# A change to a kernel

A Trainium2 kernel in Tile for eight cores. Each change is traced through the code before it is run; then its result is given, and at the end why.

## The inputs

From the reference program:

~~~python
D_MODEL = 1024
BATCH = 1
SEQ = 1024
DEPTH = 1
DEC_BATCH = 1
DEC_SEQ = 256
PAST_LEN = 128
F32 = jnp.float32
HEAD_DIM = 64
MIX_WIDTH = D_MODEL
N_HEADS_A = MIX_WIDTH // (2 * HEAD_DIM)
WIDTH_A = N_HEADS_A * HEAD_DIM
N_HEADS_B = MIX_WIDTH // (2 * HEAD_DIM)
N_KV_B = N_HEADS_B // 4
WIDTH_B = N_HEADS_B * HEAD_DIM
KV_WIDTH_B = N_KV_B * HEAD_DIM
IN_COLS = 3 * WIDTH_A + WIDTH_B + 2 * KV_WIDTH_B
SPLITS = (WIDTH_A, 2 * WIDTH_A, 3 * WIDTH_A, 3 * WIDTH_A + WIDTH_B, 3 * WIDTH_A + WIDTH_B + KV_WIDTH_B)
DILATED_PATTERNS = ((128, 1), (512, 4), (2048, 16))
ROPE_THETA = 500000.0
ROPE_DIMS_A = HEAD_DIM // 4
AXIAL_THETA = 10000.0
GRID_W = 64
Q_BLOCK = 128
N_GROUPS = 4
EXPERTS_PER_GROUP = 8
N_EXPERTS = N_GROUPS * EXPERTS_PER_GROUP
TOP_K_IN_GROUP = 2
D_EXPERT = D_MODEL // 2
MOE_BLOCK = 128
EPS = 1e-6
NEG = -1e30
kernel_name = 'hybrid_dilated_axial_hmoe_encoder'
_drawn_inputs = setup_float32
def setup_float32(seed: int = 0) -> dict:
    key = jax.random.key(0)
    ks = jax.random.split(key, 26)
    D = D_MODEL
    nrm = jax.random.normal
    return {
        'x_prompt': nrm(ks[0], (BATCH, SEQ, D), F32),
        'x_sample': nrm(ks[1], (DEC_BATCH, DEC_SEQ, D), F32),
        'c_prompt': nrm(ks[2], (BATCH, D), F32),
        'c_sample': nrm(ks[3], (DEC_BATCH, D), F32),
        'ln1_g': 1.0 + 0.05 * nrm(ks[4], (DEPTH, D), F32),
        'ln2_g': 1.0 + 0.05 * nrm(ks[5], (DEPTH, D), F32),
        'w_ada': 0.5 * D ** -0.5 * nrm(ks[6], (DEPTH, D, 6 * D), F32),
        'b_ada': 0.02 * nrm(ks[7], (DEPTH, 6 * D), F32),
        'w_in': D ** -0.5 * nrm(ks[8], (DEPTH, D, IN_COLS), F32),
        'w_out': MIX_WIDTH ** -0.5 * nrm(ks[9], (DEPTH, MIX_WIDTH, D), F32),
        'qn_g': 1.0 + 0.05 * nrm(ks[10], (DEPTH, HEAD_DIM), F32),
        'kn_g': 1.0 + 0.05 * nrm(ks[11], (DEPTH, HEAD_DIM), F32),
        'on_a_g': 1.0 + 0.05 * nrm(ks[12], (DEPTH, WIDTH_A), F32),
        'on_b_g': 1.0 + 0.05 * nrm(ks[13], (DEPTH, WIDTH_B), F32),
        'w_rg': D ** -0.5 * nrm(ks[14], (DEPTH, D, N_GROUPS), F32),
        'b_rg': 0.01 * nrm(ks[15], (DEPTH, N_GROUPS), F32),
        'w_re': D ** -0.5 * nrm(ks[16], (DEPTH, D, N_EXPERTS), F32),
        'b_re': 0.01 * nrm(ks[17], (DEPTH, N_EXPERTS), F32),
        'w1': D ** -0.5 * nrm(ks[18], (DEPTH, N_EXPERTS, D, D_EXPERT), F32),
        'w3': D ** -0.5 * nrm(ks[19], (DEPTH, N_EXPERTS, D, D_EXPERT), F32),
        'w2': D_EXPERT ** -0.5 * nrm(ks[20], (DEPTH, N_EXPERTS, D_EXPERT, D), F32),
        'lnf_g': 1.0 + 0.05 * nrm(ks[21], (D,), F32),
        'w_adaf': 0.5 * D ** -0.5 * nrm(ks[22], (D, 2 * D), F32),
        'b_adaf': 0.02 * nrm(ks[23], (2 * D,), F32),
    }
def setup_float32(seed=0):
    import zlib
    import numpy as np
    out = dict(_drawn_inputs(seed))
    spreads = {}
    factors = {'ln1_g': 4.974,
     'ln2_g': 3.299,
     'qn_g': 8.0,
     'kn_g': 8.0,
     'on_a_g': 4.43,
     'on_b_g': 4.625,
     'b_rg': 37.895,
     'b_re': 8.0}
    for name, (base, spread) in spreads.items():
        noise = np.random.default_rng([zlib.crc32(name.encode()), seed]).standard_normal(out[name].shape)
        drawn = base * np.exp(spread * noise) if base else spread * noise
        out[name] = jnp.asarray(drawn.astype(out[name].dtype))
    for name, factor in factors.items():
        out[name] = (out[name] * factor).astype(out[name].dtype)
    return out
def setup_inputs():
    return {k: jnp.asarray(v).astype(jnp.bfloat16) for k, v in setup_float32(0).items()}
~~~

## The kernel

This version passes the check below. Parts that the changes do not touch are left out, as marked.

~~~python
import numpy as np
import concourse.bass as bass
from concourse import mybir
from concourse.kernels.custom_comms.mesh import (
    tile_mesh_allgather_device as mesh_ag,
    tile_mesh_alltoall_device as mesh_a2a,
)
from concourse.replica_groups import get_dma_mask_from_physical, logical_to_physical_core_id
from concourse.libnrt import PhysicalAddress
F32 = mybir.dt.float32
BF16 = mybir.dt.bfloat16
F16 = mybir.dt.float16
U32 = mybir.dt.uint32
I32 = mybir.dt.int32
ACT = mybir.ActivationFunctionType
ALU = mybir.AluOpType
AX = mybir.AxisListType
ds = bass.ds
RG = [list(range(8))]
AXES = ("core_a", "core_b", "hbm")
EPS = 1e-6
def input_shard_spec():
    e = (None, AXES, None, None)
    return {"w1": e, "w3": e, "w2": e}
def _tables():
    f = np.float32
    p = np.arange(128)
    tok = np.concatenate([np.arange(1024), np.arange(256)]).reshape(10, 128).T
    def tab(pos, n, theta):
        inv = (theta ** (-np.arange(0, n, 2, dtype=f) / n)).astype(f)
        ang = pos.astype(f)[..., None] * inv
        return np.cos(ang).astype(f), np.sin(ang).astype(f)
    ca, sa = tab(tok, 16, f(500000.0))
    cr, sr = tab(tok // 64, 32, f(10000.0))
# ... lines 35 to 44 left out
    iota = np.tile(np.arange(128, dtype=f), (128, 1))
# ... lines 46 to 55 left out
    misc = np.concatenate([ident, pad, tri, iota, tokid, sel, tsel.reshape(128, 320), fold, p[:, None] // 32 == np.arange(4), p[:, None] % 32 == np.arange(32)], 1).astype(f)
    return misc, rope, mask
def kernel(tc, ins, outs):
    nc = tc.nc
# ... lines 60 to 63 left out
    V, S, G, T = nc.vector, nc.scalar, nc.gpsimd, nc.tensor
    def rsqrt(out, in0, scale, eps):
        V.tensor_scalar(out=out, in0=in0, scalar1=scale, scalar2=eps, op0=ALU.mult, op1=ALU.add)
        S.activation(out=out, in_=out, func=ACT.Sqrt)
        V.reciprocal(out=out, in_=out)
# ... lines 69 to 81 left out
    h2all = nc.dram_tensor("h2all", [1280, 1024], F16)
    pbuf = nc.dram_tensor("pbuf", [1408, 1024], BF16)
    from contextlib import ExitStack
    with ExitStack() as top:
        pp = top.enter_context(tc.tile_pool(name="pp", bufs=1))
        ps = top.enter_context(tc.psum_pool(name="ps", bufs=2))
        def ps_s():
            return ps.tile([128, 1024], F32, tag="s", name="ps_s")
        def ps_s3(shape, dt=F32):
            return ps.tile(shape, dt, tag="s", name="ps_s3")
        def ps_t(shape, dt):
            return ps.tile(shape, dt, tag="t", name="ps_t")
        def ps_o(shape, dt=F32):
            return ps.tile(shape, dt, tag="o", name="ps_o")
        qk_cm = tc.tile_pool(name="qk", bufs=1)
        qk = qk_cm.__enter__()
        p1_cm = tc.tile_pool(name="p1", bufs=1)
        p1 = p1_cm.__enter__()
        misc = pp.tile([128, 129], F32, name="misc")
        ct = pp.tile([128, 2, 8], BF16, name="ct")
        nc.sync.dma_start(out=ct[:, 0, :], in_=ins["c_prompt"][0].rearrange("(p k) -> p k", k=8))
        nc.sync.dma_start(out=ct[:, 1, :], in_=ins["c_sample"][0].rearrange("(p k) -> p k", k=8))
        xT = p1.tile([128, 8, 1280], BF16, name="xT")
        xsrc = [ins["x_prompt"][0][i * 128 : (i + 1) * 128, :] for i in range(8)]
        xsrc += [ins["x_sample"][0][i * 128 : (i + 1) * 128, :] for i in range(2)]
        xts = [p1.tile([128, 1024], BF16, tag=f"xt{i}", name=f"xt{i}") for i in range(10)]
        def load_x(i):
            nc.sync.dma_start(out=xts[i][:], in_=xsrc[i])
        wa = p1.tile([128, 8, 8, 128], BF16, name="wa")
        w_ada = ins["w_ada"][0].rearrange("(p k) n -> p k n", k=8)
        w_adaf = ins["w_adaf"].rearrange("(p k) n -> p k n", k=8)
        def load_mod(q):
            src = w_ada if q < 6 else w_adaf
            base = (q if q < 6 else q - 6) * 1024
            nc.sync.dma_start(out=wa[:, :, q, :], in_=src[:, :, ds(pid * 128 + base, 128)])
        vrow = pp.tile([24, 128], BF16, name="vrow")
# ... lines 118 to 129 left out
        W = p1.tile([128, 8, 384], BF16, name="W")
        win = ins["w_in"][0].rearrange("(k p) n -> p k n", p=128)
        kv = pid // 4
        def load_W(k0, k1):
            for i, off in enumerate((pid * 64, pid * 64 + 512, pid * 64 + 1536, kv * 64 + 2048, pid * 64 + 1024, kv * 64 + 2176)):
                nc.sync.dma_start(out=W[:, k0:k1, i * 64 : i * 64 + 64], in_=win[:, k0:k1, ds(off, 64)])
        load_W(0, 4)
        load_W(4, 8)
        tabs = p1.tile([128, 842], F32, name="tabs")
        rope = p1.tile([128, rope_np.shape[1]], F32, name="rope")
        gq = p1.tile([128, 2, 64], BF16, name="gq")
        gown = pp.tile([64, 2], BF16, name="gown")
        mask = qk.tile([128, 1920], F32, name="mask")
        Wr = pp.tile([128, 8, 36], BF16, name="Wr")
        brow = pp.tile([1, 36], BF16, name="brow")
        zero = p1.tile([128, 1024], BF16, name="zero")
# ... lines 146 to 180 left out
        identB = pp.tile([128, 128], BF16, name="identB")
        V.tensor_copy(out=identB[:], in_=identF)
        identH = pp.tile([128, 128], F16, name="identH")
        V.tensor_copy(out=identH[:], in_=identF)
        gsc = pp.tile([64, 2], F32, name="gsc")
        triH = pp.tile([128, 128], F16, name="triH")
        iotaH = pp.tile([128, 128], F16, name="iotaH")
        onesH = pp.tile([128, 128], F16, name="onesH")
        onesB = pp.tile([128, 128], BF16, name="onesB")
        selH = pp.tile([2, 256], F16, name="selH")
        tselH = pp.tile([12, 4, 80], F16, name="tselH")
        tg = pp.tile([128, 10, 4, 3], F16, name="tg")
        def late_constants():
            G.tensor_copy(out=gsc[:], in_=gown[:])
            G.tensor_copy(out=triH[:], in_=triF)
            G.tensor_copy(out=iotaH[:], in_=iotaF)
            G.memset(onesH[:], 1.0)
            G.memset(onesB[:], 1.0)
            G.tensor_copy(out=selH[:], in_=selF)
            G.tensor_copy(out=tselH[:].rearrange("p q t -> p (q t)"), in_=tselF)
            G.tensor_copy(out=tg[:, :, :, 0], in_=tokidF.unsqueeze(2).to_broadcast([128, 10, 4]))
        cf = pp.tile([128, 16], F32, name="cf")
# ... lines 203 to 207 left out
        cs4 = pp.tile([128, 8, 4], F16, name="cs4")
# ... lines 209 to 211 left out
        vec = pp.tile([128, 24], F32, name="vec")
        modc = pp.tile([128, 8, 8, 2], F32, name="modc")
        def mod_mm(q0, q1):
            n = q1 - q0
            pm = ps_o([128, n, 4])
            for q in range(n):
                for kc in range(8):
                    T.matmul(pm[:, q, :], lhsT=wa[:, kc, q0 + q, :], rhs=cs4[:, kc, :], start=(kc == 0), stop=(kc == 7))
            ml = pp.tile([128, n, 2], F32, name=f"ml{q0}")
            V.tensor_tensor(out=ml[:], in0=pm[:, :, 0:2], in1=vec[:, q0:q1].unsqueeze(2).to_broadcast([128, n, 2]), op=ALU.add)
            V.tensor_tensor(out=ml[:], in0=pm[:, :, 2:4], in1=ml[:], op=ALU.add)
            return ml
        def mod_ag(q0, q1, ml):
            n = q1 - q0
            pr = ps_o([2 * n, 128])
            T.transpose(pr[:], ml[:].rearrange("p q s -> p (q s)"), identF)
            row = pp.tile([2 * n, 128], F32, name=f"mrow{q0}")
            V.tensor_copy(out=row[:], in_=pr[:])
            allm = p1.tile([2 * n, 8, 128], F32, name=f"mall{q0}")
            mesh_ag(tc, allm[:], row[:], "R a c -> S a R c", replica_groups=RG)
            return allm
        def do_mod(q0, q1):
            return mod_ag(q0, q1, mod_mm(q0, q1))
        def turn_mod(q0, q1, allm):
            n = q1 - q0
            pt = ps_t([128, 8, 2 * n], F32)
            for r in range(8):
                T.transpose(pt[:, r, :], allm[:, r, :], identF[0 : 2 * n, 0 : 2 * n])
            return pt
        def use_mod(q0, q1, pt):
            V.tensor_copy(out=modc[:, :, q0:q1, :], in_=pt[:].rearrange("p r (q s) -> p r q s", s=2))
        SH1, SC1, G1, SH2, SC2, G2, SHF, SCF = range(8)
        def gain(q, vo, name):
            t = pp.tile([128, 8, 2], F32, name=name)
            V.scalar_tensor_tensor(
                out=t[:], in0=modc[:, :, q, :], scalar=1.0, in1=vec[:, vo : vo + 8].unsqueeze(2).to_broadcast([128, 8, 2]), op0=ALU.add, op1=ALU.mult
            )
            return t
        ssq = pp.tile([128, 10], F32, name="ssq")
        def x_tile(i):
            pt = ps_t([128, 8, 128], BF16)
            for k in range(8):
                T.transpose(pt[:, k, :], xts[i][:, k * 128 : (k + 1) * 128], identB[:])
            V.tensor_copy(out=xT[:, :, i * 128 : (i + 1) * 128], in_=pt[:])
        def x_square(i):
            junk = p1.tile([128, 1024], BF16, tag="xt0" if i > 1 else "sq", name="junk")
            S.activation(out=junk[:], in_=xts[i][:], func=ACT.Square, accum_out=ssq[:, i : i + 1])
        aWh = p1.tile([128, 2, 8, 384], F16, name="aWh")
        aWl = p1.tile([128, 2, 8, 256], BF16, name="aWl")
        def fold(s):
            for kc in range(8):
                sc = a1[:, kc, s : s + 1]
                S.activation(out=aWh[:, s, kc, :], in_=W[:, kc, :], func=ACT.Copy, scale=sc)
                V.scalar_tensor_tensor(out=aWl[:, s, kc, :], in0=W[:, kc, 0:256], scalar=sc, in1=aWh[:, s, kc, 0:256], op0=ALU.mult, op1=ALU.subtract)
        rx = pp.tile([128, 10], F32, name="rx")
        def x_rms(c0, c1):
            rsqrt(rx[:, c0:c1], ssq[:, c0:c1], 1.0 / 1024, EPS)
        cosB = rope[:, 160:800].rearrange("p (t d) -> p t d", d=64)
        sinB = rope[:, 800:1440].rearrange("p (t d) -> p t d", d=64)
        cosG = p1.tile([128, 10, 2, 64], F32, name="cosG")
        sinG = p1.tile([128, 10, 2, 64], F32, name="sinG")
        gqf = p1.tile([128, 2, 64], F32, name="gqf")
        gsw = p1.tile([128, 2, 64], F32, name="gsw")
        gv = gqf[:].rearrange("p g (h w i) -> p (g h) w i", h=2, w=2)
        sv = gsw[:].rearrange("p g (h w i) -> p (g h) w i", h=2, w=2)
        def rope_gains():
            V.tensor_copy(out=gqf[:, 0, :], in_=gq[:, 0, :])
            V.tensor_scalar_mul(gqf[:, 1, :], gq[:, 1, :], 8.0)
            V.tensor_copy(out=sv[:, :, 0, :], in_=gv[:, :, 1, :])
            V.tensor_copy(out=sv[:, :, 1, :], in_=gv[:, :, 0, :])
            for g in range(2):
                G.tensor_tensor(out=cosG[:, :, g, :], in0=cosB, in1=gqf[:, g, :].unsqueeze(1).to_broadcast([128, 10, 64]), op=ALU.mult)
                G.tensor_tensor(out=sinG[:, :, g, :], in0=sinB, in1=gsw[:, g, :].unsqueeze(1).to_broadcast([128, 10, 64]), op=ALU.mult)
        proj = p1.tile([128, 10, 384], F32, name="proj")
        qs = [qk.tile([128, 3, 1280], F16, name=f"qs_{h}") for h in range(2)]
        vh = qk.tile([128, 10, 128], F16, name="vh")
        cosA = rope[:, 0:80].rearrange("p (t d) -> p t d", d=8)
        sinA = rope[:, 80:160].rearrange("p (t d) -> p t d", d=8)
        def qkv_mm(t, hook=None):
            pq = ps_s()
            for j in range(2):
# ... lines 293 to 300 left out
                if hook and j == 0:
                    hook(pq)
            return pq
        def two(i):
            return lambda pq: (x_tile(i), x_tile(i + 1))
        def qkv_out(t, pq, js=(0, 1)):
            s = 0 if t < 8 else 1
            for j in js:
                tt = t + j
                V.scalar_tensor_tensor(out=proj[:, tt, :], in0=pq[:, j * 512 : j * 512 + 384], scalar=rx[:, tt : tt + 1], in1=biasb[:, s, :], op0=ALU.mult, op1=ALU.add)
        def rope_head(t0, E=G):
            t1 = t0 + 2
            n = t1 - t0
            xa = proj[:, t0:t1, 0:128].rearrange("p t (g d) -> p t g d", g=2)
            x1, x2 = xa[:, :, :, 0:8], xa[:, :, :, 8:16]
            ca = cosA[:, t0:t1].unsqueeze(2).to_broadcast([128, n, 2, 8])
            sa = sinA[:, t0:t1].unsqueeze(2).to_broadcast([128, n, 2, 8])
            tm = [p1.tile([128, n, 2, 8], F32, tag=f"ra{i}", name="ra") for i in range(4)]
            E.tensor_tensor(out=tm[0][:], in0=x1, in1=ca, op=ALU.mult)
# ... lines 320 to 323 left out
            E.tensor_tensor(out=x2, in0=tm[2][:], in1=tm[3][:], op=ALU.add)
            pr = proj[:, t0:t1, 0:256].rearrange("p t (h g d) -> p t h g d", h=2, g=2)
            stg = qk.tile([128, n, 2, 3, 2, 64], F16, tag="stg", bufs=2, name="stg")
            def split(h):
                q, kk = pr[:, :, h, 0, :], pr[:, :, h, 1, :]
                S.copy(out=stg[:, :, h, 0, 0, :], in_=q)
                S.copy(out=stg[:, :, h, 2, 0, :], in_=kk)
                E.tensor_copy(out=stg[:, :, h, 0, 1, :], in_=stg[:, :, h, 0, 0, :])
                V.tensor_sub(stg[:, :, h, 1, 0, :], q, stg[:, :, h, 0, 0, :])
                V.tensor_sub(stg[:, :, h, 2, 1, :], kk, stg[:, :, h, 2, 0, :])
                E.tensor_copy(out=stg[:, :, h, 1, 1, :], in_=stg[:, :, h, 1, 0, :])
            def rotate():
                xb = proj[:, t0:t1, 128:256]
                t2 = p1.tile([128, n, 128], F32, tag="t2", name="t2")
                xs = xb.rearrange("p t (h w i) -> p t h w i", h=4, w=2)
                t2v = t2[:].rearrange("p t (h w i) -> p t h w i", h=4, w=2)
                sg = sinG[:, t0:t1].rearrange("p t g (h w i) -> p t (g h) w i", h=2, w=2)
                for w in range(2):
                    G.tensor_tensor(out=t2v[:, :, :, w, :], in0=xs[:, :, :, 1 - w, :], in1=sg[:, :, :, w, :], op=ALU.mult)
                return t2
            return stg, split, rotate
        def rope_calc(t0):
            t1 = t0 + 2
            n = t1 - t0
            stg, split, rotate = rope_head(t0)
            split(0)
            xb = proj[:, t0:t1, 128:256]
            sq = p1.tile([128, n, 128], F32, tag="sq", name="sq")
            S.activation(out=sq[:], in_=xb, func=ACT.Square)
            st = p1.tile([128, n, 2], F32, tag="st", name="st")
            V.tensor_reduce(out=st[:], in_=sq[:].rearrange("p t (g d) -> p t g d", g=2), axis=AX.X, op=ALU.add)
            rsqrt(st[:], st[:], 1.0, 64 * EPS)
            t2 = rotate()
            V.tensor_tensor(out=sq[:], in0=xb, in1=cosG[:, t0:t1].rearrange("p t g d -> p t (g d)"), op=ALU.mult)
            V.tensor_add(sq[:], sq[:], t2[:])
            V.tensor_tensor(
                out=xb.rearrange("p t (g d) -> p t g d", g=2),
                in0=sq[:].rearrange("p t (g d) -> p t g d", g=2),
                in1=st[:].unsqueeze(3).to_broadcast([128, n, 2, 64]),
                op=ALU.mult,
            )
            split(1)
            vv = proj[:, t0:t1, 256:384]
            S.copy(out=vh[:, t0:t1, :], in_=vv)
            rope_calc.last = st
            return stg
        rot = qk.tile([128, 2, 128], F32, name="rot")
        def finish_last(t0, stg, rotate):
            t1 = t0 + 2
            n = t1 - t0
            S.copy(out=vh[:, t0:t1, :], in_=proj[:, t0:t1, 256:384])
            xb = proj[:, t0:t1, 128:256]
            sq = p1.tile([128, n, 128], F32, tag="sq", name="sq")
            S.activation(out=sq[:], in_=xb, func=ACT.Square)
            st, sy, sn = (qk.tile([128, n, 2], F32, name=f"st{i}") for i in range(3))
            V.tensor_reduce(out=st[:], in_=sq[:].rearrange("p t (g d) -> p t g d", g=2), axis=AX.X, op=ALU.add)
            t2 = rotate()
            G.tensor_tensor(out=rot[:], in0=xb, in1=cosG[:, t0:t1].rearrange("p t g d -> p t (g d)"), op=ALU.mult)
            G.tensor_tensor(out=rot[:], in0=rot[:], in1=t2[:], op=ALU.add)
            G.tensor_scalar(out=st[:], in0=st[:], scalar1=64 * EPS, scalar2=None, op0=ALU.add)
            newton(sy[:], st[:], sn[:], G)
            rg = rot[:].rearrange("p t (g d) -> p t g d", g=2)
            G.tensor_tensor(out=rg, in0=rg, in1=sy[:].unsqueeze(3).to_broadcast([128, n, 2, 64]), op=ALU.mult)
            for g, a in ((0, 0), (1, 2)):
                G.tensor_copy(out=stg[:, :, 1, a, 0, :], in_=rg[:, :, g, :])
                lo = stg[:, :, 1, 1, 0, :] if g == 0 else stg[:, :, 1, 2, 1, :]
                G.tensor_tensor(out=lo, in0=rg[:, :, g, :], in1=stg[:, :, 1, a, 0, :], op=ALU.subtract)
            for a in range(2):
                G.tensor_copy(out=stg[:, :, 1, a, 1, :], in_=stg[:, :, 1, a, 0, :])
        def rope_T(t0, stg, hs=(0, 1)):
            t1 = t0 + 2
            for h in hs:
                pt = ps_t([128, 3, 2, 128], F16)
                for a in range(3):
                    for t in range(2):
                        T.transpose(pt[:, a, t, :], stg[:, t, h, a].rearrange("p c d -> p (c d)"), identH[:])
                (S.copy if h else V.tensor_copy)(out=qs[h][:, :, t0 * 128 : t1 * 128], in_=pt[:].rearrange("p a t q -> p a (t q)"))
        class Q:
            def __init__(self, n, h, t0, i, nk):
                self.n, self.h, self.t0, self.i, self.nk, self.L = n, h, t0, i, nk, nk * 128
            def scores(self):
                h, t0, L = self.h, self.t0, self.L
                self.sc = ps_s()
                qt = slice((t0 + self.i) * 128, (t0 + self.i + 1) * 128)
                for c in range(0, L, 512):
                    w = min(512, L - c)
                    kk = slice(t0 * 128 + c, t0 * 128 + c + w)
                    T.matmul(self.sc[:, c : c + w], lhsT=qs[h][:, 0, qt], rhs=qs[h][:, 2, kk], start=True, stop=False)
                    T.matmul(self.sc[:, c : c + w], lhsT=qs[h][:, 1, qt], rhs=qs[h][:, 2, kk], start=False, stop=True)
            def rowmax(self):
                L = self.L
                self.nm = at.tile([128, 1], F32, tag="nm", bufs=4, name="nm")
                if self.h == 0:
                    mx = at.tile([128, 1], F32, tag="mx", bufs=4, name="mx")
                    sm = at.tile([128, 1024], F32, tag="sm", bufs=2, name="sm")
                    mo = 896 - self.i * 128
                    V.tensor_tensor_reduce(
                        out=sm[:, :L], in0=self.sc[:, :L], in1=mask[:, mo : mo + L], scale=1.0, scalar=-3.0e38, op0=ALU.add, op1=ALU.max, accum_out=mx[:]
                    )
                    self.src = sm
                    V.tensor_scalar_mul(self.nm[:], mx[:], -1.0)
                else:
                    self.src = self.sc
                    V.tensor_reduce(out=self.nm[:], in_=self.sc[:, :L], axis=AX.X, op=ALU.max, negate=True)
            def exp(self):
                self.den = at.tile([128, 1], F32, tag="den", bufs=5, name="den")
                self.p = at.tile([128, 1024], F16, tag="p", bufs=3, name="p")
                S.activation(out=self.p[:, : self.L], in_=self.src[:, : self.L], func=ACT.Exp, bias=self.nm[:], accum_out=self.den[:])
            def inv(self):
                V.reciprocal(out=self.den[:], in_=self.den[:])
            def flip(self):
                self.pt = ps_t([128, 8, 128], F16)
                for k in range(self.nk):
                    T.transpose(self.pt[:, k, :], self.p[:, k * 128 : (k + 1) * 128], identH[:])
            def evac(self):
                a = at.tile([128, 5, 128], F16, tag="pTa", bufs=3, name="pTa")
                b = at.tile([128, 3, 128], F16, tag="pTb", bufs=3, name="pTb")
                V.tensor_copy(out=a[:], in_=self.pt[:, 0:5])
                S.copy(out=b[:], in_=self.pt[:, 5:8])
                self.pT = [a[:, k, :] for k in range(5)] + [b[:, k, :] for k in range(3)]
            def pv(self):
                hs = slice(self.h * 64, self.h * 64 + 64)
                self.po = ps_o([128, 64])
                for k in range(self.nk):
                    T.matmul(self.po[:], lhsT=self.pT[k], rhs=vh[:, self.t0 + k, hs], start=(k == 0), stop=(k == self.nk - 1))
            def norm(self):
                self.ob = at.tile([128, 64], F32, tag="osb", bufs=4, name="osb")
                V.tensor_scalar_mul(self.ob[:], self.po[:], self.den[:])
            def square(self):
                jk = at.tile([128, 64], F32, tag="jk", bufs=1, name="jk")
                t = self.t0 + self.i
                S.activation(out=jk[:], in_=self.ob[:], func=ACT.Square, accum_out=sst[self.h][:, t : t + 1])
            def send(self):
                pt = ps_o([64, 128])
                T.transpose(pt[:], self.ob[:], identF)
                S.activation(out=osend[self.h][:, self.t0 + self.i, 0:128], in_=pt[:], func=ACT.Copy, scale=gsc[0:64, self.h : self.h + 1])
        class Pair:
            def __init__(self, n, h):
                self.n, self.h = n, h
            def scores(self):
                h = self.h
                self.sc = ps_s()
                kk = slice(1024, 1280)
                for i in range(2):
                    qt = slice(1024 + i * 128, 1152 + i * 128)
                    for a in range(2):
                        T.matmul(self.sc[:, i * 256 : i * 256 + 256], lhsT=qs[h][:, a, qt], rhs=qs[h][:, 2, kk], start=(a == 0), stop=(a == 1))
            def rowmax(self):
                self.nm = qk.tile([128, 2], F32, name=f"nm2{self.h}")
                if self.h == 0:
                    mx = qk.tile([128, 2], F32, name="mx2")
                    sm = p1.tile([128, 512], F32, tag="xt0", name="sm2")
                    for i in range(2):
                        mo, c = 896 - i * 128, slice(i * 256, i * 256 + 256)
                        V.tensor_tensor_reduce(
                            out=sm[:, c], in0=self.sc[:, c], in1=mask[:, mo : mo + 256], scale=1.0, scalar=-3.0e38, op0=ALU.add, op1=ALU.max, accum_out=mx[:, i : i + 1]
                        )
                    self.src = sm
                    V.tensor_scalar_mul(self.nm[:], mx[:], -1.0)
                else:
                    self.src = self.sc
                    V.tensor_reduce(out=self.nm[:], in_=self.sc[:, 0:512].rearrange("p (i k) -> p i k", i=2), axis=AX.X, op=ALU.max, negate=True)
            def exp(self):
                self.den = qk.tile([128, 2], F32, name=f"den2{self.h}")
                self.p = (qk if self.h else p1).tile([128, 512], F16, tag=f"xt{1 + self.h}", name="p2")
                for i in range(2):
                    c = slice(i * 256, i * 256 + 256)
                    S.activation(out=self.p[:, c], in_=self.src[:, c], func=ACT.Exp, bias=self.nm[:, i : i + 1], accum_out=self.den[:, i : i + 1])
            def inv(self):
                V.reciprocal(out=self.den[:], in_=self.den[:])
            def flip(self):
                self.pt = ps_t([128, 8, 128], F16)
                for k in range(4):
                    T.transpose(self.pt[:, k, :], self.p[:, k * 128 : (k + 1) * 128], identH[:])
            def evac(self):
                self.pT = (qk if self.h else p1).tile([128, 4, 128], F16, tag=f"xt{3 + self.h}", name="pT2")
                V.tensor_copy(out=self.pT[:], in_=self.pt[:, 0:4])
            def pv(self):
                hs = slice(self.h * 64, self.h * 64 + 64)
                self.po = ps_o([128, 2, 64])
                for i in range(2):
                    for k in range(2):
                        T.matmul(self.po[:, i, :], lhsT=self.pT[:, 2 * i + k, :], rhs=vh[:, 8 + k, hs], start=(k == 0), stop=(k == 1))
            def norm(self):
                self.ob = qk.tile([128, 2, 64], F32, name=f"osb2{self.h}")
                V.tensor_tensor(out=self.ob[:], in0=self.po[:], in1=self.den[:].unsqueeze(2).to_broadcast([128, 2, 64]), op=ALU.mult)
            def square(self):
                jk = at.tile([128, 64], F32, tag="jk", bufs=1, name="jk")
                for i in range(2):
                    S.activation(out=jk[:], in_=self.ob[:, i, :], func=ACT.Square, accum_out=sst[self.h][:, 8 + i : 9 + i])
            def send(self):
                pt = ps_o([64, 2, 128])
                for i in range(2):
                    T.transpose(pt[:, i, :], self.ob[:, i, :], identF)
                S.activation(
                    out=osend[self.h][:, :, 128:160], in_=pt[:].rearrange("p i (r t) -> p (i r) t", t=32), func=ACT.Copy, scale=gsc[0:64, self.h : self.h + 1]
                )
# ... lines 521 to 532 left out
        sh4 = pp.tile([128, 8, 4], F16, name="sh4")
# ... lines 534 to 543 left out
        bc = pp.tile([128, 3, 2], F32, name="bc")
        bhl = pp.tile([128, 2, 3, 2], F16, name="bhl")
# ... lines 546 to 549 left out
        biasb = p1.tile([128, 2, 384], F32, name="biasb")
# ... lines 551 to 580 left out
        x_square(7)
        x_rms(6, 8)
        st4 = rope_calc(4)
        pq = qkv_mm(8, two(6))
        qkv_out(8, pq)
        ml = mod_mm(2, 8)
        rope_T(2, st2)
        st8 = rope_calc(8)
        xown = pp.tile([128, 8, 160], BF16, name="xown")
        nc.sync.dma_start(out=xown[:, :, 0:128], in_=xT[:, :, ds(pid * 128, 128)])
        nc.sync.dma_start(out=xown[:, :, 128:160], in_=xT[:, :, ds(pid * 32 + 1024, 32)])
        malls = []
        pq = qkv_mm(6, lambda pq: (malls.append(mod_ag(2, 8, ml)), rope_T(4, st4)))
        (mall,) = malls
        order.__exit__(None, None, None)
        warm = pp.tile([1, 1], F32, name="warm")
        mallH = qk.tile([12, 1024], F16, name="mallH")
        pairs = [Pair(h, h) for h in range(2)]
        tiles = pairs + [(0, 0, i, 8) for i in range(8)] + [(1, 0, i, 8) for i in range(8)]
        tiles = tiles[:2] + [Q(n + 2, *a) for n, a in enumerate(tiles[2:])]
        with tc.manual_schedule(engines={mybir.EngineType.PE, mybir.EngineType.Activation, mybir.EngineType.DVE}):
            S.activation(out=warm[:], in_=rope_calc.last[0:1, 0, 0:1], func=ACT.Exp, scale=0.0)
            rope_T(8, st8, (0,))
            pairs[0].scores()
            rope_T(8, st8, (1,))
            pairs[1].scores()
            qkv_out(6, pq)
            st6, split, rotate = rope_head(6, V)
            pairs[0].rowmax()
            split(0)
            pairs[1].rowmax()
            pairs[0].exp()
            rope_T(6, st6, (0,))
            pairs[1].exp()
            pairs[0].inv()
            pairs[0].flip()
            tiles[2].scores()
            pairs[0].evac()
            finish_last(6, st6, rotate)
            pairs[0].pv()
            pairs[0].norm()
            G.tensor_copy(out=mallH[:], in_=mall[:].rearrange("a r c -> a (r c)"))
            modT = turn_mod(2, 8, mall)
        p1_cm.__exit__(None, None, None)
        def wload(pool, name, inner, e0=0, e1=4, late=None):
            kk = 4096 // inner
            t = pool.tile([128, e1 - e0, kk, inner], BF16, name=f"sb_{name}_{e0}")
            for e in range(e0, e1):
                if late is not None:
                    edge = t[0:64, e - e0].rearrange("p (c k) n -> p c k n", c=4)[:, :, 0, 0:2]
                    tc.keep_in_program_order(G.tensor_copy(out=edge, in_=late[0:64, 0:4, 0:2]))
                src = ins[name][0][e].rearrange("(k p) n -> p k n", p=128)
                for c in range(0, kk, kk // 4):
                    nc.sync.dma_start(out=t[:, e - e0, c : c + kk // 4], in_=src[:, c : c + kk // 4])
            return t
        late = top.enter_context(tc.tile_pool(name="late", bufs=1, side="right", reuse_waits="tile"))
        wl_cm = tc.tile_pool(name="wl", bufs=1, side="right", reuse_waits="tile")
        wl = wl_cm.__enter__()
        wo_cm = tc.tile_pool(name="wo", bufs=1, side="right", reuse_waits="tile")
        wo = wo_cm.__enter__()
        at_cm = tc.tile_pool(name="at", bufs=1, reuse_waits="tile")
        at = at_cm.__enter__()
        grid = at.tile([128, 36], F32, name="grid")
        nc.sync.dma_start(out=grid[:], in_=misc_d[:, 1115:1151])
        Wst = []
        for h in range(2):
            t = wo.tile([128, 4, 1024], BF16, name=f"Wout{h}")
            src = ins["w_out"][0][h * 512 : (h + 1) * 512, :].rearrange("(r q d) n -> r d q n", q=4, d=16)
            for r in range(8):
                nc.sync.dma_start(out=t[r * 16 : r * 16 + 16], in_=src[r])
# ... lines 651 to 654 left out
        aWr = late.tile([128, 2, 2, 8, 36], F16, name="aWr")
        sh2 = pp.tile([128, 2, 8, 2], F16, name="sh2")
        def fold_router():
            awf = at.tile([128, 2, 8, 36], F32, tag="sm", bufs=2, name="awf")
            for s in range(2):
                G.tensor_tensor(out=awf[:, s], in0=Wr[:], in1=a2[:, :, s : s + 1].to_broadcast([128, 8, 36]), op=ALU.mult)
            G.tensor_copy(out=aWr[:, 0], in_=awf[:])
            G.tensor_tensor(out=aWr[:, 1], in0=awf[:], in1=aWr[:, 0], op=ALU.subtract)
        def shift_halves():
            G.tensor_copy(out=sh2[:, 0], in_=modc[:, :, SH2, :])
            G.tensor_tensor(out=sh2[:, 1], in0=modc[:, :, SH2, :], in1=sh2[:, 0], op=ALU.subtract)
        class Router:
            def rows(self):
                self.pc2 = ps_o([2, 36])
                T.matmul(self.pc2[:], lhsT=onesB[0:1, 0:2], rhs=brow[:], start=True, stop=False)
                for hl in range(2):
                    for m in range(8):
                        T.matmul(self.pc2[:], lhsT=sh2[:, hl, m, :], rhs=Wr[:, m, :], start=False, stop=(hl == 1 and m == 7))
            def split(self):
                self.crow = pp.tile([2, 2, 36], F16, name="crow")
                V.tensor_copy(out=self.crow[:, 0], in_=self.pc2[:])
                V.tensor_tensor(out=self.crow[:, 1], in0=self.pc2[:], in1=self.crow[:, 0], op=ALU.subtract)
            def spread(self):
                self.pcb = ps_o([128, 2, 36])
                for s in range(2):
                    for hl in range(2):
                        T.matmul(self.pcb[:, s, :], lhsT=selH[:, s * 128 : (s + 1) * 128], rhs=self.crow[:, hl], start=(hl == 0), stop=(hl == 1))
            def done(self):
                cbias = late.tile([128, 2, 36], F32, name="cbias")
                V.tensor_copy(out=cbias[:], in_=self.pcb[:])
                return cbias
        const = Router()
        rowb = late.tile([80, 4, 1024], F16, name="rowb")
        mallR = rowb[0:12, 1, :]
        G.tensor_copy(out=mallR, in_=mallH[:])
        def make_row(q, eng):
            pt = ps_s()
            for c in range(2):
                T.matmul(pt[0:80, c * 512 : (c + 1) * 512], lhsT=tselH[:, q, :], rhs=mallR[:, c * 512 : (c + 1) * 512], start=True, stop=True)
            if q == 2:
                V.scalar_tensor_tensor(out=rowb[:, q, :], in0=pt[0:80, :], scalar=1.0, in1=lnfb[:], op0=ALU.add, op1=ALU.mult)
            else:
                eng(out=rowb[:, q, :], in_=pt[0:80, :])
        osend = [at.tile([64, 8, 160], F16, name=f"osend{h}") for h in range(2)]
        sst = [at.tile([128, 10], F32, name=f"sst{h}") for h in range(2)]
        lnfb = late.tile([80, 1024], BF16, name="lnfb")
        nc.sync.dma_start(out=lnfb[:], in_=ins["lnf_g"].rearrange("(o n) -> o n", o=1).to_broadcast([80, 1024]))
        epsT = late.tile([128, 1], F32, name="epsT")
        G.memset(epsT[:], EPS)
        onesF = at.tile([128, 128], F32, name="onesF")
        G.memset(onesF[:], 1.0)
        x2T = late.tile([128, 8, 160], F32, name="x2T")
        class P:
            def __init__(self, h):
                self.h = h
            def spread(self):
                self.tail = at.tile([128, 2, 4], F32, tag="tail", bufs=2, name="tail")
                m4 = grid[:, 0:4].unsqueeze(1).to_broadcast([128, 2, 4])
                V.tensor_tensor(out=self.tail[:], in0=m4, in1=sst[self.h][:, 8:10].unsqueeze(2).to_broadcast([128, 2, 4]), op=ALU.mult)
            def gather(self):
                pst = ps_o([8, 160])
                T.matmul(pst[:, 128:160], lhsT=self.tail[:].rearrange("p i s -> p (i s)"), rhs=grid[:, 4:36], start=True, stop=True)
                T.transpose(pst[:, 0:128], sst[self.h][:, 0:8], identF)
                self.ssend = at.tile([8, 160], F32, tag="ssend", bufs=2, name="ssend")
                V.tensor_copy(out=self.ssend[:], in_=pst[:])
            def exchange(self):
                self.orec = at.tile([128, 4, 160], F16, tag="orec", bufs=2, name="orec")
                self.ssr = at.tile([8, 160], F32, tag="ssr", bufs=2, name="ssr")
                with tc.collective(replica_groups=RG, shared_outs=[self.orec[:], self.ssr[:]], sems=2) as cc:
                    i0 = cc.remote_dma_broadcast_einops(self.ssr[:], self.ssend[:], remote_sem=cc.sems[0], rearrange="R (S a) t -> S (R a) t", sizes=dict(a=1))
                    i1 = cc.remote_dma_broadcast_einops(
                        self.orec[:], osend[self.h][:], remote_sem=cc.sems[1], rearrange="R (q d) S t -> S (R d) q t", sizes=dict(q=4, d=16)
                    )
                    cc.wait_inc(cc.sems[0], i0, acquire=[self.ssr[:]])
                    cc.wait_inc(cc.sems[1], i1, acquire=[self.orec[:]])
            def rms(self):
                pss = ps_o([128, 160])
                T.matmul(pss[:], lhsT=onesF[0:8, :], rhs=self.ssr[:], start=True, stop=True)
                v, ro, t = (at.tile([128, 160], F32, tag=n, name=n) for n in ("rv", "ro", "rt"))
                if self.h:
                    S.activation(out=v[:], in_=pss[:], func=ACT.Sqrt, scale=1.0 / 512, bias=epsT[:])
                    V.reciprocal(out=ro[:], in_=v[:])
                else:
                    V.tensor_scalar(out=v[:], in0=pss[:], scalar1=1.0 / 512, scalar2=EPS, op0=ALU.mult, op1=ALU.add)
                    newton(ro[:], v[:], t[:], G)
                self.gr = at.tile([128, 8, 160], F32, tag="gr", name="gr")
                for m0, m1, eng in ((0, 3, V if self.h else G), (3, 8, G)):
                    for s, (c0, c1) in enumerate(((0, 128), (128, 160))):
                        sh = [128, m1 - m0, c1 - c0]
                        eng.tensor_tensor(
                            out=self.gr[:, m0:m1, c0:c1],
                            in0=modc[:, m0:m1, G1, s : s + 1].to_broadcast(sh),
                            in1=ro[:, c0:c1].unsqueeze(1).to_broadcast(sh),
                            op=ALU.mult,
                        )
            def mm(self, m0, m1, which=None, psum=None):
                which = range(m0, m1) if which is None else which
                if m0 in which:
                    self.pj = (psum or (ps_o if self.h else ps_s3))([128, m1 - m0, 160])
                    self.ms = slice(m0, m1)
                for m in which:
                    for q in range(4):
                        T.matmul(self.pj[:, m - m0, :], lhsT=Wst[self.h][:, q, m * 128 : (m + 1) * 128], rhs=self.orec[:, q, :], start=(q == 0), stop=(q == 3))
            def add(self):
                ms, gr = self.ms, self.gr
                V.tensor_tensor(out=gr[:, ms], in0=self.pj[:], in1=gr[:, ms], op=ALU.mult)
                V.tensor_tensor(out=x2T[:, ms], in0=gr[:, ms], in1=(x2T if self.h else xown)[:, ms], op=ALU.add)
        N = len(tiles)
        P0, P1 = P(0), P(1)
        ET = mybir.EngineType
        with tc.manual_schedule(engines={ET.PE, ET.Activation, ET.DVE}):
            for j in range(2, N + 4):
# ... lines 767 to 769 left out
                if j == 6:
                    rope_T(6, st6, (1,))
                if at_(1) and j > 2:
                    at_(1).exp()
                if at_(2):
                    at_(2).evac()
                if j == 9:
                    cbias = const.done()
                    P0.spread()
                    P1.spread()
                if j == 8:
                    const.rows()
# ... lines 782 to 790 left out
                if at_(1):
                    at_(1).inv()
                if at_(3):
                    at_(3).norm()
                if at_(4):
                    at_(4).send()
                    at_(4).square()
                if at_(1):
                    at_(1).flip()
                if j == 15:
                    P0.rms()
                if j == 3:
                    shift_halves()
                if j == 11:
                    fold_router()
                if j == 8:
                    const.spread()
                if j == N:
                    P0.mm(0, 3, (0,))
                if j == N + 2:
                    P0.mm(0, 3, (1, 2))
                if j == 13:
                    P0.gather()
                    P0.exchange()
            P1.gather()
            P1.exchange()
            S.activation(out=warm[:], in_=identF[0:1, 0:1], func=ACT.Sqrt)
            P0.add()
            P0.mm(3, 6)
            P0.add()
            P0.mm(6, 8, psum=ps_o)
            P0.add()
            P1.rms()
            xsq = at.tile([128, 8, 160], BF16, tag="sm", bufs=2, name="xsq")
            x2h = at.tile([128, 8, 160], F16, tag="sm", bufs=2, name="x2h")
            x2la = at.tile([128, 2, 8, 160], F16, name="x2la")
            x2l, x2a = x2la[:, 0], x2la[:, 1]
            part = ps_t([128, 3, 76], F32)
            xqt = xsq[:].rearrange("p m (q t) -> p m t q", t=2)
            def after(m0, m1):
                ms = slice(m0, m1)
                last = m1 == 8
                S.copy(out=x2h[:, ms], in_=x2T[:, ms])
                S.activation(out=xsq[:, ms], in_=x2T[:, ms], func=ACT.Square)
                (V if last else G).tensor_tensor(out=x2l[:, ms], in0=x2T[:, ms], in1=x2h[:, ms], op=ALU.subtract)
            def modulate(m0, m1, eng):
                ms = slice(m0, m1)
                for s, (c0, c1) in enumerate(((0, 128), (128, 160))):
                    eng.tensor_tensor(out=x2a[:, ms, c0:c1], in0=x2T[:, ms, c0:c1], in1=a2[:, ms, s : s + 1].to_broadcast([128, m1 - m0, c1 - c0]), op=ALU.mult)
            def router_mm(g):
                m0, m1 = groups[g]
                def squares():
                    for j in range(2):
                        for m in range(m0, m1):
                            f = dict(start=m == m0, stop=m == m1 - 1)
                            T.matmul(part[:, g, j : j + 1], lhsT=xsq[:, m, j * 32 : j * 32 + 128], rhs=onesB[:, 0:1], **f)
                        for m in range(m0, m1):
                            f = dict(start=m == m0, stop=m == m1 - 1)
                            T.matmul(part[0:80, g, 74 + j : 75 + j], lhsT=xqt[:, m, j, :], rhs=onesB[:, 0:1], **f)
                def logits():
                    n = m1 - m0
                    for j in range(2):
                        i = 0
                        for m, k in [(m, k) for k in (0, 1) for m in range(m0, m1)] + [(m, 2) for m in range(m0, m1)]:
                            a, hl = ((x2h, 0), (x2h, 1), (x2l, 0))[k]
                            T.matmul(part[:, g, 2 + j * 36 : 38 + j * 36], lhsT=a[:, m, j * 32 : j * 32 + 128], rhs=aWr[:, hl, j, m, :], start=(i == 0), stop=(i == 3 * n - 1))
                            i += 1
# ... lines 858 to 864 left out
            for i, g in enumerate(groups):
                P1.mm(*g)
                if i == 0:
                    make_row(3, S.copy)
                P1.add()
                after(*g)
            modulate(0, 3, G)
# ... lines 872 to 874 left out
            sums, r2 = late.tile([128, 76], F32, name="sums"), late.tile([128, 4], F32, name="r2")
# ... lines 876 to 884 left out
            for t in range(2):
                pt = ps.tile([80, 8, 128], F16, tag="s", name="ps_h")
# ... lines 887 to 892 left out
        wl2 = top.enter_context(tc.tile_pool(name="wl2", bufs=1, reuse_waits="tile"))
        mo = top.enter_context(tc.tile_pool(name="mo", bufs=2, reuse_waits="tile"))
        kp = top.enter_context(tc.tile_pool(name="kp", bufs=1, reuse_waits="tile"))
        mid_cm = tc.tile_pool(name="mid", bufs=1, reuse_waits="tile")
        mid = mid_cm.__enter__()
        w2.append(wload(wl2, "w2", 1024, 2, 4, late=P1.orec))
        foldF = kp.tile([128, 144], F32, name="foldF")
        nc.sync.dma_start(out=foldF[:], in_=misc_d[:, 971:1115])
        foldB = kp.tile([128, 144], BF16, name="foldB")
        G.tensor_copy(out=foldB[:], in_=foldF[:])
        x2k = kp.tile([80, 2, 1024], F16, name="x2k")
        x2v = x2T[:].rearrange("p m (q t) -> p m t q", t=2)
        def keep_x2(t):
            pt = ps_s()
            for m in range(8):
                T.transpose(pt[0:80, m * 128 : (m + 1) * 128], x2v[:, m, t, :], identF)
            S.copy(out=x2k[:, t, :], in_=pt[0:80, :])
        sm1 = lambda name, n=1: mid.tile([128, 2, n], F32, name=name)
# ... lines 911 to 914 left out
        hrow = mid.tile([80, 2, 1024], F16, name="hrow")
        gts = mid.tile([32, 160], F32, name="gts")
# ... lines 917 to 953 left out
        gtr = mid.tile([4, 8, 160], F32, name="gtr")
# ... lines 955 to 963 left out
        mkc = pp.tile([128, 10, 4], F16, name="mkc")
        pos = pp.tile([128, 10, 4], F16, name="pos")
        neg = mid.tile([128, 10, 4], F16, name="neg")
        cnt4 = pp.tile([1, 4], F32, name="cnt4")
        cntf = pp.tile([1, 1], F32, name="cntf")
        cnt = pp.tile([1, 1], U32, name="cnt")
# ... lines 970 to 988 left out
        def count():
            pc = ps_t([1, 40], F32)
            T.matmul(pc[:], lhsT=onesH[:, 0:1], rhs=flat(mkc[:]), start=True, stop=True)
            V.tensor_reduce(out=cnt4[:], in_=pc[:].rearrange("p (j e) -> p e j", e=4), axis=AX.X, op=ALU.add)
            V.tensor_reduce(out=cntf[:], in_=cnt4[:], axis=AX.X, op=ALU.max)
            V.tensor_copy(out=cnt[:], in_=cntf[:])
        yp = top.enter_context(tc.tile_pool(name="yp", bufs=1, reuse_waits="tile"))
        yall = [yp.tile([80, 8, 1024], BF16, name=f"yall{t}") for t in range(2)]
        def warm_pe(n):
            pw = ps_s()
            for _ in range(n):
                T.matmul(pw[:, 0:512], lhsT=onesH[:], rhs=iotaH[:].unsqueeze(1).to_broadcast([128, 4, 128]), start=True, stop=True)
        IO = bass.IndirectOffsetOnAxis
        tiny = lambda name, dt=F32, n=4: mo.tile([128, n], dt, name=name)
        class Slots:
            def __init__(self):
                self.pidx = ps_o([128, 4, 3])
                self.ix = mo.tile([128, 4, 3], F32, name="ix")
                self.gidx, self.sif, self.sidx = tiny("gidx", U32), tiny("sif"), tiny("sidx", U32)
                self.xe = [None] * 4
            def find(self, e):
                sall = mo.tile([128, 10, 128], F16, name="sall")
# ... lines 1011 to 1020 left out
                self.xe[e] = mo.tile([128, 1024], F16, name="xe", bufs=4)
                G.indirect_dma_start(out=self.xe[e][:], out_offset=None, in_=h2all[:, :], in_offset=IO(ap=self.gidx[:, e : e + 1], axis=0))
            def targets(self):
                ix, sif = self.ix, self.sif
                V.tensor_scalar(out=sif[:], in0=ix[:, :, 2], scalar1=-1.0, scalar2=padF, op0=ALU.add, op1=ALU.mult)
                V.tensor_sub(sif[:], ix[:, :, 0], sif[:])
                V.tensor_copy(out=self.sidx[:], in_=sif[:])
        class Expert:
            def __init__(self, sl, e):
                self.sl, self.e = sl, e
            def flip(self):
                pt = ps_t([128, 8, 128], F16)
                for m in range(8):
                    T.transpose(pt[:, m, :], self.sl.xe[self.e][:, m * 128 : (m + 1) * 128], identH[:])
                self.xeT = [mo.tile([128, 4, 128], F16, name=f"xeT{i}") for i in range(2)]
                V.tensor_copy(out=self.xeT[1][:], in_=pt[:, 4:8])
                (V.tensor_copy if self.e else S.copy)(out=self.xeT[0][:], in_=pt[:, 0:4])
            def up(self, w, pd, ms):
                for m in ms:
                    for k in range(8):
                        T.matmul(pd[:, m, :], lhsT=w[:, self.e, k, m * 128 : (m + 1) * 128], rhs=self.xeT[k // 4][:, k % 4, :], start=(k == 0), stop=(k == 7))
            def a(self):
                pd = ps_o([128, 4, 128])
                self.up(w1, pd, range(4))
                self.sil = mo.tile([128, 4, 128], F32, name="sil")
                S.activation(out=self.sil[:], in_=pd[:], func=ACT.Silu)
            def b(self):
                pd = ps_o([128, 4, 128])
                self.ac = mo.tile([128, 4, 128], F16, name="ac")
                for m in (slice(0, 2), slice(2, 4)):
                    self.up(w3, pd, range(m.start, m.stop))
                    V.tensor_tensor(out=self.ac[:, m], in0=pd[:, m], in1=self.sil[:, m], op=ALU.mult)
            def down(self):
                e, sl = self.e, self.sl
                ys = mo.tile([128, 1024], BF16, name="ys")
# ... lines 1056 to 1070 left out
        def experts(mid_work=None):
# ... lines 1072 to 1084 left out
            with tc.manual_schedule(engines={ET.PE, ET.Activation, ET.DVE}):
# ... lines 1086 to 1100 left out
                if mid_work:
                    mid_work[2]()
            return res
        def early():
            count()
            keep_x2(1)
        def late_work():
            for t in range(2):
                tc.keep_in_program_order(G.memset(yall[t][:], 0.0))
            return nc.values_load(cnt[0:1, 0:1], min_val=0, max_val=1280)
        def last_rows():
            make_row(2, S.copy)
            make_row(1, S.copy)
# ... lines 1114 to 1119 left out
        fi = top.enter_context(tc.tile_pool(name="fi", bufs=1, side="right"))
        arec = [fi.tile([128, 5, 1024], BF16, name=f"arec{t}") for t in range(2)]
        pv2 = pbuf[0:1280, :].rearrange("(sq t) d -> sq t d", t=2)
        with tc.collective(replica_groups=RG, shared_outs=[a[:] for a in arec], sems=2) as cc:
            inc = [
# ... lines 1125 to 1129 left out
        fs = fi.tile([80, 2], F32, name="fs")
        jk = fi.tile([80, 1024], BF16, name="jk")
        x3 = [fi.tile([80, 1024], F16, name=f"x3{t}") for t in range(2)]
        x3g = [fi.tile([80, 1024], F16, name=f"x3g{t}") for t in range(2)]
        yo = [fi.tile([80, 1024], BF16, name=f"yo{t}") for t in range(2)]
        def gather(t, n):
            c = slice(n * 512, n * 512 + 512)
            pr = ps_o([80, 512])
            for g in range(5):
                T.matmul(pr[:], lhsT=foldB[:, 64 - 16 * g : 144 - 16 * g], rhs=arec[t][:, g, c], start=(g == 0), stop=(g == 4))
            V.tensor_tensor(out=x3[t][:, c], in0=pr[:], in1=rowb[:, 0, c], op=ALU.mult)
            V.tensor_tensor(out=x3[t][:, c], in0=x3[t][:, c], in1=x2k[:, t, c], op=ALU.add)
        def square(t):
            S.activation(out=jk[:], in_=x3[t][:], func=ACT.Square, accum_out=fs[:, t : t + 1])
            S.activation(out=fs[:, t : t + 1], in_=fs[:, t : t + 1], func=ACT.Sqrt, scale=1.0 / 1024, bias=epsT[0:80])
            V.tensor_tensor(out=x3g[t][:], in0=x3[t][:], in1=rowb[:, 2, :], op=ALU.mult)
        def finish(t):
            V.reciprocal(out=fs[:, t : t + 1], in_=fs[:, t : t + 1])
            V.tensor_scalar_mul(x3g[t][:], x3g[t][:], fs[:, t : t + 1])
            V.tensor_tensor(out=yo[t][:], in0=x3g[t][:], in1=rowb[:, 1, :], op=ALU.add)
# ... lines 1150 to 1174 left out
~~~

## The check

Each version is built for the chip and then run in the instruction-level simulator with its race detector on. The run must end, and the outputs must be finite and agree with the reference within bounds. A version can fail by a data race, a semaphore race, a deadlock, NaN or inf, wrong values, a read of memory that it has not written, or a refusal by the build. The simulator fills memory that was never written with NaN and refuses most reads of bytes that still belong to an earlier tile. Tile gives a tile its slot at its first write; tiles of one tag take their slots in the order in which the code first writes them, while other ready work may be reordered; a deadlock over slots is found when the kernel is built.

## Change 1, to the kernel above

~~~diff
--- before.py
+++ after.py
@@ -368,13 +368,18 @@
             rope_calc.last = st
             return stg
         rot = qk.tile([128, 2, 128], F32, name="rot")
-        def finish_last(t0, stg, rotate):
+        def square_last(t0):
             t1 = t0 + 2
             n = t1 - t0
             S.copy(out=vh[:, t0:t1, :], in_=proj[:, t0:t1, 256:384])
             xb = proj[:, t0:t1, 128:256]
             sq = p1.tile([128, n, 128], F32, tag="sq", name="sq")
             S.activation(out=sq[:], in_=xb, func=ACT.Square)
+            return sq
+        def finish_last(t0, stg, rotate, sq):
+            t1 = t0 + 2
+            n = t1 - t0
+            xb = proj[:, t0:t1, 128:256]
             st, sy, sn = (qk.tile([128, n, 2], F32, name=f"st{i}") for i in range(3))
             V.tensor_reduce(out=st[:], in_=sq[:].rearrange("p t (g d) -> p t g d", g=2), axis=AX.X, op=ALU.add)
             t2 = rotate()
@@ -609,6 +614,7 @@
             pairs[0].rowmax()
             split(0)
             pairs[1].rowmax()
+            sq6 = square_last(6)
             pairs[0].exp()
             rope_T(6, st6, (0,))
             pairs[1].exp()
@@ -616,7 +622,7 @@
             pairs[0].flip()
             tiles[2].scores()
             pairs[0].evac()
-            finish_last(6, st6, rotate)
+            finish_last(6, st6, rotate, sq6)
             pairs[0].pv()
             pairs[0].norm()
             G.tensor_copy(out=mallH[:], in_=mall[:].rearrange("a r c -> a (r c)"))
@@ -819,8 +825,8 @@
             P0.mm(3, 6)
             P0.add()
             P0.mm(6, 8, psum=ps_o)
+            P1.rms()
             P0.add()
-            P1.rms()
             xsq = at.tile([128, 8, 160], BF16, tag="sm", bufs=2, name="xsq")
             x2h = at.tile([128, 8, 160], F16, tag="sm", bufs=2, name="x2h")
             x2la = at.tile([128, 2, 8, 160], F16, name="x2la")
~~~

### Trace

1. The diff, hunk by hunk.
 - Hunk 1 splits `finish_last`: the copy into `vh[:, 6:8]`, the tile `sq` (pool p1, tag "sq", one slot) and the Square move to `square_last`; `finish_last` takes `sq` as an argument.
 - Hunk 2 calls `square_last(6)` after `pairs[1].rowmax()` and before `pairs[0].exp()`, inside the manual schedule for PE, Activation and DVE.
 - Hunk 3 passes `sq6`.
 - Hunk 4 puts `P1.rms()` ahead of the last `P0.add()`. It touches `pss` (tag "o", two slots), `rv`, `ro`, `rt`, `gr` (pool at, bufs=1) and P0's `gr`.

2. Names in hunk 1. `finish_last` still uses `n` for `st`, `t1` for `cosG`, and `xb` for `rot`; all are redefined. `sq` is the parameter. `square_last` returns `sq`. No name is lost.

3. Data of `square_last(6)`. It reads `proj[:, 6:8, 128:384]`, written by `qkv_out(6, pq)` on DVE earlier in the order. `rope_head(6, V)` rotates only columns 0:128 in the printed part. Does anything rewrite `proj[:, 6:8, 128:256]` before the old place? `finish_last` writes its rotated result to `rot`, not to `proj`; `split(0)` reads h=0, columns 0:128. The Square therefore reads the same values.

4. Tag "sq" between the new first write and the reduce. Is another "sq" tile first written in between? The printed users are `rope_calc` (before the block) and `x_square` with i ≤ 1. `Pair` uses "xt0", "xt1" and "xt3" in p1, and qk's own tags for h=1. The slot's earlier owner is `rope_calc(8)`'s or another call's `sq`, whose last reader is a DVE multiply by `st`, issued before the manual block or ordered ahead of it; that does not depend on anything later. No slot wait closes a cycle.

5. ACT order in the block: warm, `rope_T(8, (1,))` copy, `split(0)` copies, `vh` copy, Square, exp of pair 0. The Square waits on DVE's `qkv_out(6)`, which ACT already needed for `split(0)`. DVE's `pairs[0].rowmax()` waits on PE scores, which need the qs copies that precede. No ACT instruction waits on a later one. `vh[:, 6:8]` is written earlier than before; its readers are `pv` of the main tiles, and pairs read `8 + k`. That write is safe.

6. Hunk 4, `gr`. `self.gr = at.tile([128, 8, 160], F32, tag="gr", name="gr")` sits in `at` with `bufs=1`, so P0's and P1's `gr` share one slot. P1's `gr` is first written in `P1.rms()`: for h=1, `(0, 3, V)` on DVE, then `(3, 8, G)`.

7. Who still reads P0's `gr`? `P0.add()` for ms = 6:8: `in0=self.pj[:], in1=gr[:, ms]`, written back to `gr[:, ms]`, then read into `x2T[:, ms]`. In the new order this comes after P1's first write of the slot. Can P1's write wait for P0's release? A release depends on all accessors of the tile, and the last accessors are these two DVE instructions.

8. The order on DVE there. `with tc.manual_schedule(engines={ET.PE, ET.Activation, ET.DVE}):` opens at the j loop, and `P1.gather()` through the router code is at its body's indentation. DVE thus keeps program order: `V.reciprocal(out=ro...)`, then `V.tensor_tensor(out=self.gr[:, 0:3, ...])` of P1, then `P0.add()`'s multiply. The first P1 `gr` write needs the slot, whose release needs the multiply and add behind it on the same in-order queue. That is a cycle.

9. Could the G part write first and escape? `for m0, m1, eng in ((0, 3, V), (3, 8, G))`: G also writes the same tile, so it needs the same slot and waits for the same release. Neither write can precede P0's last read. Could the slot pass on without waiting? `reuse_waits="tile"` on `at` governs only the waits on the bytes of released pools; even if the slot did pass, the later P0 read would meet bytes owned by P1's tile, a refused read. With the release defined over all accessors, the cycle is found first, at build.

10. The other tags. `rv`, `ro`, `rt` of P0 were last read by P0's `rms` at j == 15, so they are free. `pss` is a third "o" tile around `P0.mm(6, 8, psum=ps_o)`: the order of first writes is P1 gather's `pst`, pj(6:8), then `pss`. With two slots `pss` takes the one of `pst`, released by the `ssend` copy. P0's pj stays live without a cycle there.

11. Weighing. Hunks 1 to 3 stand. Hunk 4 asks for the single `gr` slot while its old tile has two DVE accesses still to come behind the asking instruction. The forecast is a deadlock over slots reported when the kernel is built; a read of another tile's bytes is the lesser alternative.

Verdict before the run: it deadlocks (chance of passing: 3 in 100).

### Result

The version deadlocked.

~~~text
concourse.bass_interp.DeadlockException: Deadlock detected!
Tile gr_2034 (needed by I-2037, InstTensorTensor from kernel.py::750) is waiting for a slot of tag 'gr' (without tag= or offset=, a tile's tag is its name) of pool 'at' (bufs=1); all of that tag's slots are held by gr_1815.
Tile ps_o_2067 (needed by I-2068, InstMatmult from kernel.py::763) is waiting for a slot of tag 'o' of pool 'ps' (bufs=2); all of that tag's slots are held by ps_o_2018, ps_o_2045.
If the tiles on a line above must be live at the same time, raise bufs= for their tag or give some of them another tag.
Core 0, ins I-2036, InstTensorTensor from kernel.py::750 deadlocked waiting for instruction I-2035, InstTensorTensor from kernel.py::750 to start in instruction I-2036
Core 0, ins I-2039, InstTensorTensor from kernel.py::766 deadlocked waiting for instruction I-2036, InstTensorTensor from kernel.py::750 to start in instruction I-2039
Core 0, ins I-2040, InstTensorTensor from kernel.py::767 deadlocked waiting for instruction I-2039, InstTensorTensor from kernel.py::766 to complete in instruction I-2040
Core 0, ins I-2062, InstTensorTensor from kernel.py::766 deadlocked waiting for instruction I-2036, InstTensorTensor from kernel.py::750 to complete in instruction I-2062
Core 0, ins I-2062, InstTensorTensor from kernel.py::766 deadlocked waiting for instruction I-2040, InstTensorTensor from kernel.py::767 to start in instruction I-2062
Core 0, ins I-2063, InstTensorTensor from kernel.py::767 deadlocked waiting for instruction I-2036, InstTensorTensor from kernel.py::750 to complete in instruction I-2063
Core 0, ins I-2063, InstTensorTensor from kernel.py::767 deadlocked waiting for instruction I-2062, InstTensorTensor from kernel.py::766 to complete in instruction I-2063
Core 0, ins I-2063, InstTensorTensor from kernel.py::767 deadlocked waiting for instruction I-2035, InstTensorTensor from kernel.py::750 to complete in instruction I-2063
Core 0, ins I-2064, InstTensorCopy from concourse/ker
~~~

## Trying a fix

Steps 6 to 9 found this fault: `gr_2034`, P1's tile, waits for the one slot that P0's `gr_1815` holds, and I-2036 in turn blocks `P0.add()`, I-2039 and I-2040. The `ps_o_2067` line follows from the same block. A repair must write P1's `gr` after that add, with the statistics still early.

~~~diff
--- before.py
+++ after.py
@@ -744,4 +744,7 @@
                     V.tensor_scalar(out=v[:], in0=pss[:], scalar1=1.0 / 512, scalar2=EPS, op0=ALU.mult, op1=ALU.add)
                     newton(ro[:], v[:], t[:], G)
+                self.ro = ro
+            def gains(self):
+                ro = self.ro
                 self.gr = at.tile([128, 8, 160], F32, tag="gr", name="gr")
                 for m0, m1, eng in ((0, 3, V if self.h else G), (3, 8, G)):
@@ -806,4 +809,5 @@
                 if j == 15:
                     P0.rms()
+                    P0.gains()
                 if j == 3:
                     shift_halves()
@@ -828,4 +832,5 @@
             P1.rms()
             P0.add()
+            P1.gains()
             xsq = at.tile([128, 8, 160], BF16, tag="sm", bufs=2, name="xsq")
             x2h = at.tile([128, 8, 160], F16, tag="sm", bufs=2, name="x2h")
~~~

P0's last reads of `gr` now precede P1's first write on DVE, so the slot's release no longer lies behind its request. No tile is added, so the SBUF total stays. `pss` still takes the slot of P1's `pst`, while `P0.add()` later frees the 6:8 product for `P1.mm`. The remaining risk is a fault in the moved `sq` or `vh` writes that the cut message hides; the printed users show none. Chance of passing: 91 in 100.

The patched version passed the check.

The run confirms that the fault is gone with P1's `gr` written after the last `P0.add()`; the patched version was not run on a chip. The patch cures the fault. It gives up the early `gr` products and keeps `pss`, Sqrt and reciprocal early. "A repair must write P1's `gr` after that add" is too strong: a second slot would also remove the wait, if SBUF has room.

## Why change 1 failed

A tile's slot passes on only after all accessors of the earlier tile. The rule comes from Tile's release, and `bufs=1` in pool `at` gives `gr` one slot for both heads. Before the change, the third `P0.add()` stood ahead of `P1.rms()`, so P0's last `gr` accesses were issued on DVE before P1's first write of the slot.

On a chip. The build stops while the instructions are being ordered, so no program exists and nothing reaches a chip.

The trace in hindsight. The forecast of a deadlock was right. Steps 7 and 8 decided it, and both hold: two accesses of P0's tile were still to come, and the manual order put them behind P1's write on DVE.

Step 9's alternative, a slot passed on early and then a refused read, was a guess; the result closes it for this build. Step 3 rested on the printed part of `rope_head`. Hunks 1 to 3 remain in the patched version, which passed, so the check found no fault in what steps 2 to 5 argued. Step 10 found no separate cycle in tag "o", and the pass agrees: `pss` is still asked for ahead of the last `P0.add()`.

To carry over. When a call that allocates a tile is moved up in a manually ordered engine stream, find the tile whose slot it must take; with one slot, that is the tag's previous tile. Check that no remaining access to that tile, on any engine, stands behind the new tile's first write in that stream or depends on an instruction that does.
